# A change to a kernel

A Trainium2 kernel in Tile. Each change is traced through the code before it is run; then its result is given, and at the end why.

## The inputs

From the reference program:

~~~python
D_MODEL = 1024
BATCH = 1
SEQ = 512
DEPTH = 2
N_MIXERS = 2
N_ATTN_LAYERS = (DEPTH + 1) // 2
N_MLSTM_LAYERS = DEPTH // 2
DIL_CONFIGS = ((128, 1), (512, 4), (2048, 16))
N_GROUPS = len(DIL_CONFIGS)
ATTN_HEADS = 8
ATTN_HEAD_DIM = 128
ATTN_WIDTH = ATTN_HEADS * ATTN_HEAD_DIM
ATTN_IN_WIDTH = N_GROUPS * 3 * ATTN_WIDTH
ROT_DIM = ATTN_HEAD_DIM // 4
ROPE_THETA = 500000.0
BLOCK = 128
MLSTM_HEADS = 8
MLSTM_QK_DIM = D_MODEL // 2 // MLSTM_HEADS
MLSTM_V_DIM = D_MODEL // MLSTM_HEADS
QK_WIDTH = MLSTM_HEADS * MLSTM_QK_DIM
MLSTM_IN_WIDTH = 2 * QK_WIDTH + 2 * D_MODEL + 2 * MLSTM_HEADS
MLSTM_CHUNK = 64
CONV_WIDTH = 4
D_FF = -(-8 * D_MODEL // (3 * 256)) * 256
RMS_EPS = 1e-6
kernel_name = 'hybrid_dilated_attn_mlstm'
_drawn_inputs = setup_inputs
def setup_inputs(seed: int = 0) -> dict:
    key = jax.random.key(seed)
    ks = jax.random.split(key, 20)
    def dense(k, shape, fan_in):
        return jax.random.normal(k, shape, jnp.float32) * (fan_in ** -0.5)
    def gain(k, shape):
        return 1.0 + 0.05 * jax.random.normal(k, shape, jnp.float32)
    x = jax.random.normal(ks[0], (BATCH, SEQ, D_MODEL), jnp.float32)
    offset = jax.random.randint(ks[1], (BATCH, 1), 0, 4096, dtype=jnp.int32)
    positions = offset + jnp.arange(SEQ, dtype=jnp.int32)[None, :]
    return {
        'x': x,
        'positions': positions,
        'attn_norm': gain(ks[2], (N_ATTN_LAYERS, D_MODEL)),
        'attn_w_in': dense(ks[3], (N_ATTN_LAYERS, D_MODEL, ATTN_IN_WIDTH), D_MODEL),
        'attn_w_out': dense(ks[4], (N_ATTN_LAYERS, ATTN_WIDTH, D_MODEL), ATTN_WIDTH),
        'mlstm_norm': gain(ks[5], (N_MLSTM_LAYERS, D_MODEL)),
        'mlstm_w_in': dense(ks[6], (N_MLSTM_LAYERS, D_MODEL, MLSTM_IN_WIDTH), D_MODEL),
        'mlstm_conv_w': dense(ks[7], (N_MLSTM_LAYERS, CONV_WIDTH, 2 * QK_WIDTH), CONV_WIDTH),
        'mlstm_conv_b': 0.02 * jax.random.normal(ks[8], (N_MLSTM_LAYERS, 2 * QK_WIDTH), jnp.float32),
        'mlstm_ig_bias': 0.1 * jax.random.normal(ks[9], (N_MLSTM_LAYERS, MLSTM_HEADS), jnp.float32),
        'mlstm_fg_bias': 3.0 + 0.1 * jax.random.normal(ks[10], (N_MLSTM_LAYERS, MLSTM_HEADS), jnp.float32),
        'mlstm_head_gain': gain(ks[11], (N_MLSTM_LAYERS, D_MODEL)),
        'mlstm_w_out': dense(ks[12], (N_MLSTM_LAYERS, D_MODEL, D_MODEL), D_MODEL),
        'ffn_norm': gain(ks[13], (DEPTH, D_MODEL)),
        'ffn_w_in': dense(ks[14], (DEPTH, D_MODEL, 2 * D_FF), D_MODEL),
        'ffn_w_out': dense(ks[15], (DEPTH, D_FF, D_MODEL), D_FF),
        'final_norm': gain(ks[16], (D_MODEL,)),
    }
def setup_inputs(seed=0):
    import zlib
    import numpy as np
    out = dict(_drawn_inputs(seed))
    spreads = {}
    factors = {'attn_norm': 2.711,
     'mlstm_conv_b': 4.767,
     'mlstm_ig_bias': 200.0,
     'mlstm_fg_bias': 32.08,
     'mlstm_head_gain': 5.13}
    for name, (base, spread) in spreads.items():
        noise = np.random.default_rng([zlib.crc32(name.encode()), seed]).standard_normal(out[name].shape)
        drawn = base * np.exp(spread * noise) if base else spread * noise
        out[name] = jnp.asarray(drawn.astype(out[name].dtype))
    for name, factor in factors.items():
        out[name] = (out[name] * factor).astype(out[name].dtype)
    return out
~~~

## The kernel

This version passes the check below. Parts that the changes do not touch are left out, as marked.

~~~python
import itertools
import math
from contextlib import ExitStack, nullcontext
import numpy as np
import concourse.bass as bass
import concourse.tile as tile
from concourse import mybir
from concourse._compat import with_exitstack
F32 = mybir.dt.float32
F32R = mybir.dt.float32r
I32 = mybir.dt.int32
AF = mybir.ActivationFunctionType
ALU = mybir.AluOpType
AX = mybir.AxisListType
P = 128
SEQ = 512
D = 1024
KC = D // P
TB = SEQ // P
HEADS = 8
D_FF = 2816
FC = D_FF // P
EPS = 1e-6
NEG = -1e30
QK_SCALE = 128.0 ** -0.5
TWO_PI = 2.0 * math.pi
ROUND = 1.5 * 2.0 ** 23
C1 = 6.28125
C2 = float(np.float32(np.uint32(np.float32(TWO_PI - C1).view(np.uint32) & 0xFFFFF000).view(np.float32)))
# ... lines 30 to 37 stand in the diff
SPLITS = [(0, 0), (0, 1), (1, 0)]
K_ID, K_MB, K_INV, K_SGN, K_MT, K_MA, K_M1, K_M2, K_G, K_END = (
    0, 128, 132, 133, 134, 262, 518, 646, 774, 902)
def shape_constants():
    c = np.zeros((P, K_END), np.float32)
    p = np.arange(P)[:, None]
    j = np.arange(P)[None, :]
    c[:, K_ID:K_ID + P] = p == j
    pn, jn = 4 * (p % 32) + p // 32, 4 * (j % 32) + j // 32
    c[:, K_MA:K_MA + P] = np.where(jn >= pn, 0.0, NEG)
    c[:, K_MA + P:K_MA + 2 * P] = np.where(jn <= pn, 0.0, NEG)
    c[:, K_M1:K_M1 + P] = np.where(j <= p, 0.0, NEG)
    c[:, K_M2:K_M2 + P] = np.where((j <= p) & ((p - j) % 4 == 0), 0.0, NEG)
    c[:, K_MT:K_MT + P] = np.where(j >= p, 0.0, NEG)
    c[:, K_G:K_G + P] = p % 32 == j % 32
    c[:, K_MB:K_MB + 4] = p // 32 == np.arange(4)[None, :]
    inv = (500000.0 ** (np.arange(16) * -2.0 / 32)).astype(np.float32)
    c[:, K_INV] = np.tile(inv, 8)
    c[:, K_SGN] = np.where(np.arange(P) % 32 < 16, -1.0, 1.0)
    return c
@with_exitstack
def tile_hybrid_dilated_attn_mlstm(
    ctx, tc, x, positions, attn_norm, attn_w_in, attn_w_out, mlstm_norm, mlstm_w_in,
    mlstm_conv_w, mlstm_conv_b, mlstm_ig_bias, mlstm_fg_bias, mlstm_head_gain,
    mlstm_w_out, ffn_norm, ffn_w_in, ffn_w_out, final_norm, consts, out,
):
    nc = tc.nc
    x = x[0]
    out = out[0]
    def pool(stack, name, **kw):
        return stack.enter_context(tc.tile_pool(name=name, bufs=1, **kw))
    cp = pool(ctx, "const")
    xp = pool(ctx, "act")
    wp = pool(ctx, "w")
    ps = pool(ctx, "psum", space=bass.MemoryType.PSUM)
    cst = cp.tile([P, K_MA], F32, name="cst")
    ident = cst[:, K_ID:K_ID + P]
    mask_causal_t = cst[:, K_MT:K_MT + P]
    nc.sync.dma_start(cst[:, :K_MT], consts[:, :K_MT])
    attn_rows = cp.tile([KC, P], F32, name="attn_rows")
    nc.gpsimd.dma_start(attn_rows, attn_norm.rearrange("a (r p) -> (a r) p", p=P))
    ones = cp.tile([P, 1], F32, name="ones")
    nc.vector.memset(ones, 1.0)
    ones_r = cp.tile([P, P], F32R, name="ones_r")
    nc.vector.tensor_copy(ones_r, ones.to_broadcast([P, P]))
    idle_w = xp.tile([P, 2, SEQ], F32R, tag="x%d" % (KC - 1), name="idle_w")[:, 0]
    nc.vector.tensor_copy(idle_w, ones.to_broadcast([P, SEQ]))
    idle_ps = ps.tile([P, 512], F32, tag="t", name="idle", bufs=1)
    def idle(n):
        for i in range(n):
            nc.tensor.matmul(idle_ps, ones_r, idle_w, start=True, stop=True)
    idle(10)
    cols = cp.tile([P, 80], F32, name="cols")
    rows = cp.tile([80 - KC, P], F32, name="rows")
    row_of = {"attn": 0}
    def load_rows():
        r0 = KC
        for key, src in (
            ("mlstm", mlstm_norm[0:1]), ("ffn", ffn_norm), ("head", mlstm_head_gain[0:1]),
            ("convb", mlstm_conv_b[0:1]), ("convw", mlstm_conv_w[0]),
        ):
            flat = src.rearrange("a (r p) -> (a r) p", p=P)
            n = flat.shape[0]
            row_of[key] = r0
            nc.gpsimd.dma_start(rows[r0 - KC:r0 - KC + n, :], flat)
            r0 += n
    def transpose_rows():
        tp = ps.tile([P, 512], F32, tag="t", name="rowsT", bufs=1)
        nc.tensor.transpose(tp[:, :80 - KC], rows, ident[:80 - KC, :80 - KC])
        nc.vector.tensor_copy(cols[:, KC:], tp[:, :80 - KC])
    def col(key, i):
        return cols[:, row_of[key] + i:row_of[key] + i + 1]
    later = []
    tick = [0]
    order = itertools.count()
    def defer(n, fn):
        later.append((tick[0] + n, next(order), fn))
    def advance():
        tick[0] += 1
        run_deferred(lambda t: t <= tick[0])
# ... lines 118 to 131 left out
    def run(*fns):
# ... lines 133 to 137 left out
        for ins in nc.cur_bb.bb.instructions[n0:]:
            if ins.engine == end.engine and ins is not end:
# ... lines 140 to 142 left out
    def fenced():
        return tc.issue_after(fence[0]) if fence[0] is not None else nullcontext()
    def acc_tile(name):
        return ps.tile([P, 512], F32, tag="acc", name=name, bufs=3)
    def rsqrt_newton(tp_pool, v, n, name, y=None):
        if y is None:
# ... lines 149 to 175 left out
    def split_act(hi, lo, src, gain):
        if gain is None:
# ... lines 178 to 194 left out
    def project(pairs, w2d, c0, nk, evac, name, hook=None, ready=()):
        acc = [acc_tile("%s_%d" % (name, m)) for m in range(2)]
        for ch in range((nk + 3) // 4):
            n = min(4, nk - 4 * ch)
            whl = ready.pop(0) if ready else split_chunk(weight_chunk(w2d, ch, c0, n, "%s_k%d" % (name, ch)))
            for m in range(2):
                with fenced():
                    multiply(acc[m], whl, pairs, ch, m, nk)
                if 4 * ch + n == nk and hook is None:
                    evac(m, acc[m])
            if 4 * ch + n == nk and hook is not None:
# ... lines 206 to 253 left out
    def inverse_rms(v, name, box=None, then=None):
# ... lines 255 to 269 left out
        def hook():
# ... lines 271 to 274 left out
            if then is not None:
                then(bp)
        if box is None:
# ... lines 278 to 295 left out
    with ExitStack() as actx:
# ... lines 297 to 310 left out
        ang, n, sn, cs = (tmp[:, 0, i * P:(i + 1) * P] for i in range(4))
# ... lines 312 to 324 left out
        def rope_tables():
            nc.scalar.activation(sn, ang, AF.Sin)
            nc.scalar.activation(cs, ang, AF.Sin, scale=0.5)
            nc.vector.tensor_scalar(sn, sn, cst[:, K_SGN:K_SGN + 1], None, op0=ALU.mult)
            nc.vector.scalar_tensor_tensor(cs, cs, -2.0, cs, op0=ALU.mult, op1=ALU.mult)
            nc.vector.tensor_scalar(cs, cs, 1.0, None, op0=ALU.add)
            for c in range(4):
                s = slice(32 * c, 32 * c + 32)
                nc.gpsimd.tensor_copy(sinn[:, c * P:(c + 1) * P], sn[s])
                nc.gpsimd.tensor_copy(cosn[:, c * P:(c + 1) * P], cs[s])
# ... lines 335 to 468 left out
        def attention_pair(pr):
            nm = "a%d" % pr
# ... lines 471 to 594 left out
            def values(i, out=None):
# ... lines 596 to 609 left out
                if out is None:
                    nc.scalar.activation(o_head(2 * pr + i), op, AF.Copy)
                else:
                    out(2 * pr + i, op)
            qks = []
            for g in range(3):
                base = g * 3 * D + pr * 256
                qk = []
                qks.append(qk)
                for part in range(2):
# ... lines 620 to 627 left out
                    start = pr == 0 and g == 0 and part == 0
# ... lines 629 to 634 left out
                    else:
                        project(pair, w_in, base + part * D, KC, evac, "%sg%d%s" % (nm, g, "qk"[part]), ready=ready)
                        if pr == 0 and g == 0:
                            rotate(qk[0], sh0, True)
                    if pr == 0 and g == 0 and part == 0:
# ... lines 640 to 649 left out
            if pr < HEADS // 2 - 1:
                later_runs += ((lambda: values(0), lambda: values(1)),)
            for at, fns in zip(RUN_AT[1:] if pr < HEADS // 2 - 1 else LAST_AT, later_runs):
# ... lines 653 to 659 left out
            project(pair, w_in, 2 * D + pr * 256, KC, evac_f, nm + "g0v")
# ... lines 661 to 667 left out
            project_tokens_wide(pair, [w_in[:, (3 * g + 2) * D + pr * 256:(3 * g + 2) * D + (pr + 1) * 256]
                                       for g in (1, 2)], accs, evac_v, nm + "g12v")
            return values
        for pr in range(HEADS // 2):
            last_values = attention_pair(pr)
# ... lines 673 to 713 left out
    def norm(key, k0, name, ssum=None, wait=1):
        pair = x_tiles(name)
        add = None
        if ssum is None:
            ssum, add = squares_of(name)
        for k in range(KC):
            split_act(pair[0][k], pair[1][k], h[k], col(key, k0 + k))
            if add is not None:
# ... lines 722 to 1174 left out
    with ExitStack() as mctx:
# ... lines 1176 to 1187 left out
        def project_qk(c, hook=None):
            def evac(m, acc):
                nc.vector.tensor_tensor(pre[m][:, 3:], acc, rbc, op=ALU.mult)
            project(pair, w_in2, c * 256, KC, evac, "mqk%d" % c, hook=hook)
        def convolve(c):
            for m in range(2):
                j = 2 * c + m
                u = mp.tile([P, SEQ], F32, tag="conv", name="conv%d" % j, bufs=2)
                nc.vector.tensor_scalar(u, pre[m][:, 0:SEQ], col("convw", j), None, op0=ALU.mult)
                for w in range(1, 4):
                    nc.vector.scalar_tensor_tensor(u, pre[m][:, w:w + SEQ], col("convw", w * KC + j), u,
                                                   op0=ALU.mult, op1=ALU.add)
                nc.scalar.activation(qk[j], u, AF.Silu, bias=col("convb", j))
# ... lines 1201 to 1203 left out
        def project_v(pr):
            def evac(m, acc):
                for i in range(2):
                    tb = 2 * m + i
                    nc.scalar.activation(
                        vaug[:, tb, 2 * pr:2 * pr + 2, 0:P],
                        acc[:, i * 256:(i + 1) * 256].rearrange("p (h d) -> p h d", h=2),
                        AF.Copy, scale=rtok[:, tb:tb + 1])
            project_tokens(pair, w_in2, D + pr * 256, evac, "mv%d" % pr)
# ... lines 1213 to 1329 left out
        decays, sms, yts = {}, {}, {}
        def decay(hh):
            nm = "m%d" % hh
            nb = ps.tile([P, 512], F32, tag="t", name=nm + "nb", bufs=1)
            nc.tensor.matmul(nb, sel[:, hh, :], mneg, start=True, stop=True)
            tmp = mp.tile([P, TB, P], F32, tag="dtmp", name=nm + "d", bufs=2)
            nc.vector.tensor_tensor(tmp, blk(nb), mask_causal_t.unsqueeze(1).to_broadcast([P, TB, P]), op=ALU.add)
            es = decays[hh] = []
            for kb in range(TB):
                e = mp.tile([P, SEQ - kb * P], F32, tag="e%d" % kb, name=nm + "e", bufs=2)
                bias = lambda qb: bcol[:, pidx[kb, qb], hh:hh + 1]
                nc.scalar.activation(e[:, :P], tmp[:, kb, :], AF.Exp, bias=bias(kb))
                for qb in range(kb + 1, TB):
                    o = (qb - kb) * P
                    nc.scalar.activation(e[:, o:o + P], nb[:, qb * P:(qb + 1) * P], AF.Exp, bias=bias(qb))
                es.append(e)
        def scores(hh):
            nm = "m%d" % hh
            ks, qs, ql = stacks[hh]
            sms[hh] = decays[hh]
            for kb, e in enumerate(sms[hh]):
                w = SEQ - kb * P
                sp = ps.tile([P, 512], F32, tag="s", name=nm + "s", bufs=2)
                nc.tensor.matmul(sp[:, :w], ks[:, kb * P:(kb + 1) * P], qs[:, kb * P:], start=True, stop=False)
                nc.tensor.matmul(sp[:, :w], ks[:, kb * P:(kb + 1) * P], ql[:, kb * P:], start=False, stop=True)
                nc.vector.scalar_tensor_tensor(e, sp[:, :w], 0.125, e, op0=ALU.mult, op1=ALU.mult)
        def numerators(hh):
            nm = "m%d" % hh
            sm = sms[hh]
            num = [ps.tile([P, 512], F32, tag="o", name=nm + "num", bufs=2) for _ in range(2)]
            nv = lambda qb: num[qb // 2][:, (qb % 2) * 256:(qb % 2) * 256 + P + 1]
            for qb in range(TB):
                for kb in range(qb + 1):
                    o = (qb - kb) * P
                    nc.tensor.matmul(nv(qb), sm[kb][:, o:o + P], vaug[:, kb, hh, :],
                                     start=(kb == 0), stop=(kb == qb))
            rr = mp.tile([P, TB], F32, tag="rr", name=nm + "rr", bufs=2)
            aa = mp.tile([P, TB], F32, tag="aa", name=nm + "aa", bufs=2)
            s2 = mp.tile([P, TB], F32, tag="s2", name=nm + "s2", bufs=2)
            for t in range(2):
                den = num[t].rearrange("p (a b) -> p a b", a=2)[:, :, P]
                nc.vector.tensor_copy(rr[:, 2 * t:2 * t + 2], den)
            nc.vector.scalar_tensor_tensor(aa, rr, -1.0, rr, op0=ALU.mult, op1=ALU.max)
            nc.vector.tensor_tensor(aa, aa, bcol[:, npair:, hh], op=ALU.max)
            nc.vector.reciprocal(rr, aa)
            for qb in range(TB):
                junk = mp.tile([P, P], F32, tag="junk", name=nm + "j", bufs=2)
                nc.scalar.activation(junk, nv(qb)[:, :P], AF.Square, scale=rr[:, qb:qb + 1],
                                     accum_out=s2[:, qb:qb + 1])
            nc.vector.tensor_scalar(s2, s2, 1.0 / P, EPS, op0=ALU.mult, op1=ALU.add)
            rq = rsqrt_newton(mp, s2, TB, nm + "rq")
            nc.vector.tensor_tensor(rr, rr, rq, op=ALU.mult)
            yt = mp.tile([P, SEQ], F32, tag="yt", name=nm + "yt", bufs=2)
            for qb in range(TB):
                nc.vector.tensor_scalar(yt[:, qb * P:(qb + 1) * P], nv(qb)[:, :P], rr[:, qb:qb + 1], None,
                                        op0=ALU.mult)
            if hh in LAST_OUTPUTS:
                yts[hh] = yt
                return
            turned = npl.tile([P, SEQ], F32, tag="sq", name=nm + "yB", bufs=2)
            nc.vector.transpose(turned.rearrange("p (c i) -> p c i", i=R), yt.rearrange("p (c i) -> p c i", i=R))
            d = mdp.tile([P, SEQ], F32, tag="yD", name=nm + "yD", bufs=3)
            for a in range(TB):
                nc.gpsimd.dma_start(d.rearrange("(f j) (q a i) -> a j q f i", f=4, q=TB, a=4)[a],
                                    turned[R * a:R * (a + 1)].rearrange("p (q f i) -> p q f i", q=TB, f=4))
            y[hh] = y_tile(hh, "y%d" % hh)
            nc.gpsimd.dma_start(y[hh], d)
        def outputs(hh):
            tp = ps.tile([P, 512], F32, tag="t", name="m%dyT" % hh, bufs=1)
            for qb in range(TB):
                transpose_into(tp, qb, yts[hh][:, qb * P:(qb + 1) * P])
            y[hh] = y_tile(hh, "y%d" % hh)
            nc.scalar.activation(y[hh], tp, AF.Copy)
        def at_tick(t, fn):
            defer(base + t - tick[0], fn)
        at_tick(8, exponents)
        for p, t in enumerate(STACK_AT):
            at_tick(t, lambda p=p: stack(p))
        for hh, ts in enumerate(HEAD_AT):
            for t, fn in zip(ts, (decay, scores, numerators)):
# ... lines 1410 to 1420 stand in the diff
        for c in range(KC // 2):
            def evac(m, acc, c=c):
                j = 2 * c + m
                t = mp.tile([P, SEQ], F32, tag="conv", name="og%d" % j, bufs=2)
                nc.vector.tensor_tensor(t, acc, rbc, op=ALU.mult)
                nc.scalar.activation(t, t, AF.Tanh, scale=0.5)
                nc.vector.scalar_tensor_tensor(y[j], t, 1.0, y[j], op0=ALU.add, op1=ALU.mult)
            project(pair, w_in2, 2 * D + c * 256, KC, evac, "mo%d" % c)
        run_deferred()
        for j in range(H):
            split_act(ypair[0][j], ypair[1][j], y[j], hg[:, j:j + 1])
    ssum, add_square = squares_of("n3")
    for c in range(KC // 2):
        out_project(ypair, mlstm_w_out[0], KC, "mwo", c, c + 1)
        add_square(2 * c)
        add_square(2 * c + 1)
    pair, rbc, _, hook = norm("ffn", KC, "n3", ssum)
    with ExitStack() as fctx:
        fp = pool(fctx, "ffn1")
        dp = pool(fctx, "scratch1", space=bass.MemoryType.DRAM)
        R = 32
        hid, operands, prepare, work = output_products(1, fp, ffn_w_out[1], False)
        hD = [dp.tile([SEQ, SEQ], F32, name="hD%d" % n) for n in range(2)]
        def residual(k):
            t = npl.tile([P, SEQ // R, R], F32, tag="sq", name="hB%d" % k, bufs=2)
            nc.vector.transpose(t, h[k].rearrange("p (b i) -> p b i", i=R))
            for a_ in range(4):
                c0 = k % 4 * P + R * a_
                nc.gpsimd.dma_start(hD[k // 4].rearrange("(b i) x -> i b x", i=R)[:, :, c0:c0 + R],
                                    t[R * a_:R * (a_ + 1)])
        def during(j, i):
            if i == 3 and (j - PLAIN) // 2 < KC:
                residual(((j - PLAIN) // 2 + 4) % KC)
            operands(j, i)
        ffn_in(1, fp, pair, rbc, hook, prepare, hid, during)
        ht = {}
        for n in (1, 0):
            for tb in range(TB):
                t = ht[tb, n] = hp.tile([P, SEQ], F32, tag="h", name="ht%d_%d" % (tb, n), bufs=KC + 1)
                nc.gpsimd.dma_start(t, hD[n][tb * P:(tb + 1) * P, :])
        gbc = []
        def load_gains():
            for n, tag in enumerate(("rbc", "ssum")):
                gbc.append(npl.tile([P, 512], F32, tag=tag, name="gbc"))
                nc.gpsimd.dma_start(gbc[n], final_norm[n * 512:(n + 1) * 512].unsqueeze(0).to_broadcast([P, 512]))
                nc.gpsimd.tensor_scalar(gbc[n], gbc[n], -0.5, None, op0=ALU.mult)
        def after_p6():
            add_banks((0, 1), u_, 1)
            load_gains()
        def after_p7():
            add_banks((2, 3), u_, 1)
            finished_half((2, 3))
            with tc.issue_after(last_on(mybir.EngineType.Activation)):
                nc.scalar.activation(fr[:, TB - 1:], fss[:, TB - 1, 1:2], AF.Sqrt)
            add_banks((2, 3), u_, 0)
        fss = fp.tile([P, TB, 3], F32, name="fss")
        fpre, fv, fr, fa = (fp.tile([P, TB], F32, name="f" + n) for n in ("pre", "v", "r", "a"))
        nc.gpsimd.memset(fss, 0.0)
        def bank(tag, name):
            return ps.tile([P, 512], F32, tag=tag, name="fin" + name, bufs={"acc": 3, "t": 1}.get(tag, 2))
        c11, u_ = [bank("s", "c11") for _ in range(2)], [bank("acc", "u") for _ in range(2)]
        p5, c22 = [bank("o", "p5") for _ in range(2)], [bank("acc", "c22"), bank("t", "c22")]
        def multiply_half(acc, a, t, w, fresh=False):
            for m in range(2):
                for k in range(2):
                    for a_, b_ in SPLITS:
                        nc.tensor.matmul(acc[m], a[a_][k][:, (2 * t + m) * P:(2 * t + m + 1) * P], w[b_][:, k, :],
                                         start=(fresh and k == 0 and (a_, b_) == SPLITS[0]),
                                         stop=(k == 1 and (a_, b_) == SPLITS[-1]), skip_group_check=True)
        def output(tb, n, acc, part, cs=slice(0, 512)):
            t = ht[tb, n][:, cs]
            nc.vector.tensor_tensor(t, acc[:, cs], t, op=ALU.add)
            junk = npl.tile([P, SEQ], F32, tag="sq", name="fsq", bufs=2)
            nc.scalar.activation(junk[:, cs], t, AF.Square, accum_out=fss[:, tb, part:part + 1])
        def finished_half(tbs):
            for tb in tbs:
                t = ht[tb, 1]
                junk = npl.tile([P, SEQ], F32, tag="sq", name="fsq", bufs=2)
                nc.scalar.activation(junk, t, AF.Square, accum_out=fss[:, tb, 0:1])
                nc.gpsimd.tensor_tensor(t, t, gbc[1], op=ALU.mult)
# ... lines 1501 to 1530 left out
        for acc, tb, cs in tiles:
            todo = [e for e in last if tb >= 2 or e[0] == "rest"]
            def block_of():
                for i, (kind, a, w) in enumerate(todo):
                    block = tb - 2 if kind == "product" else tb
                    for k in range(2):
                        for a_, b_ in SPLITS:
                            wk = w[b_][k] if kind == "rest" else w[b_][:, k]
                            nc.tensor.matmul(acc[:, cs], a[a_][k][:, block * P:(block + 1) * P], wk[:, cs],
                                             start=(acc is rest_of and i == 0 and k == 0 and (a_, b_) == SPLITS[0]),
# ... lines 1541 to 1543 left out
            output(tb, 0, acc, 2 if cs.stop == 512 else 1, cs)
            if cs.start == 256:
                with tc.issue_after(last_on(mybir.EngineType.DVE)):
                    mean_before(tb)
            if cs.stop == 512:
# ... lines 1549 to 1580 left out
~~~

## The check

Each version is built for the chip and then run in the instruction-level simulator with its race detector on. The run must end, and the outputs must be finite and agree with the reference within bounds. A version can fail by a data race, a semaphore race, a deadlock, NaN or inf, wrong values, a read of memory that it has not written, or a refusal by the build. The simulator fills memory that was never written with NaN and refuses most reads of bytes that still belong to an earlier tile. Tile gives a tile its slot at its first write; tiles of one tag take their slots in the order in which the code first writes them, while other ready work may be reordered; a deadlock over slots is found when the kernel is built. The race detector takes semaphore waits and drains, with what follows from them, as order. Queue order serves between TensorE's matmuls and transposes, except in the row-tile case below; on another engine it does not order a compute instruction's write after an earlier compute instruction's read, whatever the distance. It also counts as data races, when nothing orders them, two engines on one PSUM bank and 32-partition quadrant, reads included; two matmuls from different row tiles of one tiling mode into one bank and quadrant; and two Pool instructions in which different Q7 cores both read or both write the same 16 partitions, the cores being counted from each operand's start partition. A wait on an engine's compute instruction covers its earlier compute instructions. Most reads of SBUF or PSUM bytes last written under another tensor's name are refused, padding included.

## Change 1, to the kernel above

~~~diff
--- before.py
+++ after.py
@@ -30,8 +30,8 @@
 C3 = float(np.float32(TWO_PI - C1 - C2))
 RUN_AT = (2, 3, 5, 10)
 LAST_AT = (2, 4)
-STACK_AT = (9, 11, 15, 17)
-HEAD_AT = ((9, 10, 12), (10, 11, 13), (12, 13, 15), (13, 14, 16), (15, 16, 18), (16, 17, 19), (18, 19, 21),
+STACK_AT = (9, 11, 16, 17)
+HEAD_AT = ((9, 10, 12), (10, 11, 14), (12, 13, 15), (14, 15, 16), (15, 17, 18), (16, 17, 19), (18, 19, 21),
            (19, 20, 21))
 LAST_OUTPUTS = {6: 22, 7: 23}
 W_BUFS = 3
@@ -1410,11 +1410,11 @@
                 at_tick(t, lambda hh=hh, fn=fn: fn(hh))
         for hh, t in LAST_OUTPUTS.items():
             at_tick(t, lambda hh=hh: outputs(hh))
-        for pr, cs in ((2, (0, 2)), (3, (1, 3))):
-            for c in cs:
-                project_qk(c)
-                convolve(c)
-            project_v(pr)
+        for step, i in ((project_qk, 0), (project_qk, 2), (project_v, 2), (project_qk, 1), (project_v, 3),
+                        (project_qk, 3)):
+            step(i)
+            if step is project_qk:
+                convolve(i)
         ypair = x_tiles("yo")
         hg = mp.tile([P, H], F32, name="halfgain")
         nc.vector.tensor_scalar(hg, cols[:, row_of["head"]:row_of["head"] + H], 0.5, None, op0=ALU.mult)
~~~

### Trace

1. Hunks in order.
- `STACK_AT`: `stack(2)` moves from tick 15 to 16. This touches `stacks` and the `qk` tiles it is built from.
- `HEAD_AT`: numerators(1) 13→14, decay(3) 13→14, scores(3) 14→15 (numerators(3) stays at 16), scores(4) 16→17. These touch tags `e%d`, `dtmp`, PSUM `t`, `s`, `o`.
- Projection loop: the old order was qk0, qk2, v2, qk1, qk3, v3. The new order is qk0, qk2, v2, qk1, v3, qk3. `convolve(i)` still follows each `project_qk(i)`. This touches `pre`, `conv`, `qk`, `vaug`, PSUM `acc`.

2. Loop dispatch. `step is project_qk` is true for i = 0, 2, 1, 3, so c = 0..3 are each projected and convolved once, and v2 and v3 are each projected once. Nothing is dropped. `pre[m]` is still rewritten only after the previous `convolve` has been issued. The extra distance between qk1 and qk3 creates no new sharing.

3. `vaug`. `project_v(3)` writes heads 6 and 7, and it now comes two chunks earlier. Their numerators are at tick 21, so the move helps. `project_v(2)` (heads 4, 5) keeps its place before numerators(4) at 18.

4. Slots of `e%d`, `bufs=2`. decay(hh) waits for a slot that numerators(hh-2) releases; it is enough that numerators(hh-2) is written earlier in code. `defer` sorts by tick and then by registration, and heads register in ascending order.
- decay(2) 12 / numerators(0) 12: head 0 goes first.
- decay(3) 14 / numerators(1) 14: head 1 goes first.
- decay(4) 15 / numerators(2) 15.
- decay(5) 16 / numerators(3) 16.
- decay(6) 18 / numerators(4) 18.
- decay(7) 19 / numerators(5) 19.

Each release precedes the third allocation, so no slot cycle comes from the schedule.

5. Order inside each head. Head 1 is 10, 11, 14, head 3 is 14, 15, 16, and head 4 is 15, 17, 18. decay < scores < numerators in each. Scores against stacks: heads 4 and 5 need `stack(2)` at 16 and both score at 17. Heads 6 and 7 need `stack(3)` at 17 and score at 19 and 20. At tick 17 `stack(3)` runs before scores(4), because the stacks register first. The old table already ran `stack(3)` before scores(5) at tick 17, with pair 2 still live. This relation closes as well.

6. What does `stack(2)` need? `QK_WIDTH` is 512, so four 128-wide blocks are queries (j = 0..3) and four are keys (j = 4..7). The convolution gives j = 2c+m. Heads 4 and 5 take query block 2 (from c=1) and key block 6 (from c=3, m=0). The only printed write of block 6 is `nc.scalar.activation(qk[j], u, AF.Silu, ...)` inside `convolve(3)`. That call is made after `project_qk(3)` has returned. The body of `stack` is left out, but `ks, qs, ql = stacks[hh]` feeds K and Q to scores, so it must read both blocks.

7. At which tick does `convolve(3)` come? `base` and the `advance()` calls are left out, so bound them from the passing order. Let N be the ticks between `base` and the loop. With KC = 8, `range((nk + 3) // 4)` gives 2 chunks per `project`, taken as one tick each. Let T be the ticks of one `project_v`.
- Old `stack(0)` at tick 9 needs qk[0] and qk[4], so qk2 must be complete before it: N + 4 ≤ 8, so N ≤ 4.
- Old `stack(2)` at tick 15 needs `convolve(3)` done: N + 8 + T ≤ 14.
- `outputs(7)` at tick 23 creates y[7], and the evac of `mo3` reads y[7]. In the printed body of `project`, evac follows the multiplies directly, and no advance stands before it. With the tick at a chunk's end, tick 23 must be the end of mo3's first chunk at the latest: N + 8 + 2T + 7 ≥ 23, so N + 2T ≥ 8.

With T = 2 all three give N = 4 exactly. The old ticks are then qk0 5-6, qk2 7-8, v2 9-10, qk1 11-12, qk3 13-14, v3 15-16, mo 17-24. The old stacks at 9 and 15 fall one tick after their convolutions, the earliest legal place.

8. New ticks: qk0 5-6, qk2 7-8, v2 9-10, qk1 11-12, v3 13-14, qk3 15-16. First trip: `stack(0)` at 9 comes after `convolve(2)`, good. Middle: `stack(1)` at 11 reads blocks 1 and 5, which c = 0 and 2 made, good. Changed trip: tick 16 is reached inside `project_qk(3)`, at its second chunk. `run_deferred` calls `stack(2)` there, while `convolve(3)` is called only after the project returns. Block 6 has no write yet. The projection moved by two ticks and the stack by one. In general `convolve(3)` comes after tick N + 8 + 2T ≥ 16, so the result does not depend on T = 2.

9. Could the tick sit elsewhere? If the advance ran inside a helper before evac, the bound would be N + 2T ≥ 7, and an odd N of 3 would put qk3's end at 15, saving tick 16. That needs an odd tick count before the loop, or a `base` taken mid-projection. The printed lines do not exclude it. Either way, Tile derives dependencies from issue order, so a read traced before its write gets no wait on it. The later write does not repair it.

10. `stack(3)` at 17 reads blocks 3 and 7. It runs in mo0's first chunk, after `convolve(3)`, and is sound. PSUM: scores use tag `s`, numerators `o`, decays `t`, and the moves add no tile and no bank sharing. No new operand kinds appear.

11. Weighing. Slots, `vaug`, `pre` and head order close. The one that does not is `stack(2)` at tick 16 against `convolve(3)`. By the tick bounds it is expected to read key block 6 before any write of that tile. The forecast is a refused read of never-written memory. The remaining doubt lies in the left-out placement of `base` and `advance()`.

Verdict before the run: it reads memory that it has not written, or goes out of bounds (chance of passing: 27 in 100).

### Result

The version read memory that it had not written, or went out of bounds.

~~~text
RuntimeError: Attempt to read data for sbuf tensor mqk6_7708 (id: 907) accessed memory that's potentially conflicting with
  - f0T2_6373 (line 997, id: 738)
~~~

## Trying a fix

Step 8 found it: `mqk6_7708` is its key block 6, and `f0T2_6373` names the earlier bytes. `stack(2)` must follow `convolve(3)`, so tick 17; `stack(3)` goes to 18, lest four heads' stacks be live before scores(4) and scores(5) at 17.

~~~diff
--- before.py
+++ after.py
@@ -31,5 +31,5 @@
 RUN_AT = (2, 3, 5, 10)
 LAST_AT = (2, 4)
-STACK_AT = (9, 11, 16, 17)
+STACK_AT = (9, 11, 17, 18)
 HEAD_AT = ((9, 10, 12), (10, 11, 14), (12, 13, 15), (14, 15, 16), (15, 17, 18), (16, 17, 19), (18, 19, 21),
            (19, 20, 21))
~~~

Tick 17 likely falls in mo0's first chunk, after `convolve(3)`. Stacks register before heads, so `stack(2)` precedes scores(4) and scores(5) there, and `stack(3)` at 18 precedes scores(6) at 19. The new projection order and `HEAD_AT` stay. The risks are the left-out body of `stack`, which might defer part of its work past the tick, and a tick count other than step 8's. Chance of passing: 82 in 100.

The patched version passed the check.

The run confirms that `STACK_AT = (9, 11, 17, 18)` cures the refused read, and the check found no second fault; the patched version was not run on a chip. The reordered loop and `HEAD_AT` stay. It places `stack(2)` and `stack(3)` one tick later than the change did. Moving `stack(3)` to 18 guards against a slot shortage guessed from left-out lines; no run tested 17 for it beside `stack(2)` at 17, so its need is not proven.

## Why change 1 failed

The deciding rule is Tile's: it derives its waits from the order in which the code issues the work, so a read issued before its tile's first write finds whatever the bytes held before, here those of an earlier tile.

Before the change `project_v(3)` came after `project_qk(3)`, so `convolve(3)` was issued before `stack(2)` at tick 15. A chip would be harmed too, since it would compute heads 4 and 5 from keys not yet written.

The trace in hindsight. The forecast was right, and step 8 decided it. Its base is step 6's block count and step 7's bounds, which recount correctly: N ≤ 4, N + 8 + T ≤ 14 and N + 2T ≥ 8, giving N = 4 at T = 2.

Step 11 says "never-written memory"; the tile was unwritten, but its bytes still belonged to an earlier tile.

Steps 6 to 9 rested on left-out lines: the body of `stack`, the place of `base` and the `advance()` calls. The result settles step 9's doubt about an odd N of 3, as the read did come too early. Step 10's claim that `stack(3)` at 17 is sound was not run to its end; the patched version has it at 18. Step 5's precedent was looser than it says: in the old table scores(4) at 16 came before `stack(3)` at 17, while the change puts both scores(4) and scores(5) after it; the lines that give the stacks their slots are left out, but the build accepted the change, so no slot deadlock came of it.

To carry over. When a change reorders work whose results deferred work reads, or moves that deferred work, recount the tick at which each producer is issued and compare it with the tick of every consumer, since moving both by different amounts can issue the read before the write.
